# A change to a kernel

A Trainium2 kernel in raw Bass. Each change is traced through the code before it is run; then its result is given, and at the end why.

## The inputs

From the reference program:

~~~python
D_MODEL = 1024
BATCH = 1
SEQ = 128
DEPTH = 2
DEC_BATCH = 1
DEC_SEQ = 512
PAST_LEN = 128
GRID_W = 64
N_EVEN = (DEPTH + 1) // 2
N_ODD = DEPTH // 2
NORM_EPS = 1e-6
GDN_HEADS = 4
GDN_DK = 128
GDN_DV = 128
GDN_CONV_W = 5
GDN_CHUNK = 64
HY_CH = 512
HY_ORDER = 2
HY_CONV_W = 3
HY_EMB = 33
HY_BANDS = (HY_EMB - 1) // 2
HY_FILTER_HIDDEN = 64
HY_DECAY_TARGET = 1e-2
HY_SHORT_DECAY_PCT = 0.3
HY_LONG_DECAY_PCT = 1.5
GQA_HEADS = 4
GQA_KV_HEADS = 2
GQA_HEAD_DIM = 128
MLA_HEADS = 4
MLA_Q_RANK = 256
MLA_KV_RANK = 128
MLA_NOPE_DIM = 128
MLA_ROPE_DIM = 64
MLA_V_DIM = 128
ROPE_THETA = 10000.0
Q_BLOCK = 128
GDN_QK_W = GDN_HEADS * GDN_DK
GDN_W = GDN_HEADS * GDN_DV
EVEN_SPLITS = (GDN_QK_W, GDN_QK_W, GDN_W, 2 * GDN_HEADS, 2 * GDN_HEADS, GDN_W, HY_CH, HY_CH, HY_CH, HY_CH)
EVEN_IN = sum(EVEN_SPLITS)
EVEN_MIX = GDN_W + HY_CH
GQA_W = GQA_HEADS * GQA_HEAD_DIM
GQA_KV_W = GQA_KV_HEADS * GQA_HEAD_DIM
MLA_W = MLA_HEADS * MLA_V_DIM
ODD_IN = sum(ODD_SPLITS)
~~~

The reference program's inputs, by name, type and shape:

~~~text
x_prompt: float32 [1, 128, 1024]
x_sample: float32 [1, 512, 1024]
state_gdn_fwd: float32 [1, 1, 4, 128, 128]
state_gdn_bwd: float32 [1, 1, 4, 128, 128]
cache_gqa_k: float32 [1, 1, 128, 2, 128]
cache_gqa_v: float32 [1, 1, 128, 2, 128]
cache_mla_ckv: float32 [1, 1, 128, 128]
cache_mla_kpe: float32 [1, 1, 128, 64]
c: float32 [1, 1024]
c_ctx: float32 [1024]
mod_w: float32 [2, 1024, 3072]
mod_b: float32 [2, 3072]
pre_norm_g: float32 [2, 1024]
post_norm_g: float32 [2, 1024]
even_in_w: float32 [1, 1024, 4112]
gdn_conv_w: float32 [1, 5, 1536]
gdn_a_log: float32 [1, 2, 4]
gdn_dt_bias: float32 [1, 2, 4]
gdn_norm_g: float32 [1, 128]
hyena_conv_w: float32 [1, 3, 1536]
hyena_conv_b: float32 [1, 1536]
hyena_ffn_w1: float32 [1, 33, 64]
hyena_ffn_b1: float32 [1, 64]
hyena_ffn_w2: float32 [1, 64, 64]
hyena_ffn_b2: float32 [1, 64]
hyena_ffn_w3: float32 [1, 64, 2048]
hyena_sin_freq: float32 [1, 2, 64]
hyena_bias: float32 [1, 2, 512]
even_out_w: float32 [1, 1024, 1024]
odd_in_w: float32 [1, 1024, 2496]
gqa_q_norm_g: float32 [1, 128]
gqa_k_norm_g: float32 [1, 128]
mla_q_norm_g: float32 [1, 256]
mla_q_up: float32 [1, 256, 768]
mla_kv_norm_g: float32 [1, 128]
mla_kv_up: float32 [1, 128, 1024]
odd_out_w: float32 [1, 1024, 1024]
~~~

## The kernel

This version passes the check below. Parts that the changes do not touch are left out, as marked.

~~~python
import math
from contextlib import ExitStack
import numpy as np
import concourse.bass as bass
from concourse import mybir
F32 = mybir.dt.float32
I32 = mybir.dt.int32
ALU = mybir.AluOpType
ACT = mybir.ActivationFunctionType
AXX = mybir.AxisListType.X
P = 128
D = 1024
KD = D // P
LS, LP = 512, 128
NT = (LS + LP) // P
TS = LS // P
TP = TS
# ... lines 18 to 24 left out
RQ, RKV, ROPE = 256, 128, 64
# ... lines 26 to 30 left out
BASE = 16
LEVELS = [16, 32, 64]
GROUPS = [[0, 1], [2, 3, 4]]
# ... lines 34 to 37 left out
def row(which):
    return ("row%d.%d" % which, 1)
def col(which):
# ... lines 41 to 52 stand in the diff
       ("in_q0", 3), ("fft1_back", 5)] + with_two("in_q1", 10) + [
         ("in_k0", 3), ("cumsum", 1), ("tr_q", NT), ("in_k1", 3), ("in_v0", 3), ("tr_k", NT),
# ... lines 55 to 65 left out
UNITS = [("sample", 0), ("sample", 1), ("sample", 2), ("sample", 3), ("prompt", 0),
         ("sample", 4), ("sample", 5), ("sample", 6), ("sample", 7), ("prompt", 4)]
def fill_starts(fills):
    start, at = {}, 0
# ... lines 70 to 74 left out
def unit_fills(at):
    table = [None] * len(UNITS)
# ... lines 77 to 81 left out
        table[u] = dict(table[u] or {}, **{kind: at})
# ... lines 83 to 92 left out
    for n, tiles in enumerate(GROUPS):
        groups.append({"tiles": tiles, "chains": [(t, d) for t in tiles for d in range(2)], "T1": start[f"inv{n}"],
                       "levels": [start[f"inv{n}_{l}"] for l in range(len(LEVELS))]})
# ... lines 96 to 98 left out
def constants():
# ... lines 100 to 104 left out
    lvl = [(e // BASE == c // BASE).astype(f32), (e % BASE == c[:, 0:BASE]).astype(f32),
           (e // BASE % 2 == 0).astype(f32), (e // BASE % 2 == 1).astype(f32), np.zeros((P, 14), f32)]
    for d in range(2):
        for b in LEVELS:
            cols = np.arange(P).reshape(-1, 2, b)[:, d, :].reshape(1, -1)
            rows = np.arange(P)[:, None]
# ... lines 111 to 138 stand in the diff
        out["k_pos" + name] = np.ascontiguousarray(
            np.concatenate([tt, np.cos(f * wpos), -np.sin(f * wpos)], axis=-1).astype(f32)[order].T)
        deltas = np.abs(np.linspace(math.log(1e-2) / 1.5, math.log(1e-2) / 0.3, CH, dtype=f32))
        out["k_window" + name] = np.exp(-tt * deltas[None, :]).astype(f32)[order]
    pos = np.arange(LS)
    parts = []
    for width in (128, ROPE):
        r = width // 2
        half = r // 2
        inv = (10000.0 ** (-np.arange(half, dtype=f32) * 2.0 / r)).astype(f32)
        cs, sn = [], []
        for where in (pos // 64, pos % 64):
# ... lines 151 to 156 left out
def program(nc, a, out, consts):
    start = fill_starts(FILLS)
    ctx = ExitStack()
    with ctx:
# ... lines 161 to 192 left out
        phase = sb("phase", [P, 28704])
        def view(at, *shape):
            n = int(np.prod(shape))
            v = phase[:, at:at + n]
            if len(shape) == 1:
                return v
            names = "abcd"[:len(shape)]
            return v.rearrange(f"p ({' '.join(names)}) -> p {' '.join(names)}",
# ... lines 201 to 212 stand in the diff
        minus = [view(23552, NT, 512), hT[:, 4:8, :].rearrange("p k n -> p (k n)").rearrange("p (t n) -> p t n", t=NT)]
        pflat = pad[:, :, :].rearrange("p s n -> p (s n)")
# ... lines 215 to 221 stand in the diff
        rows = view(26120, 256)
        film_w = view(26376, 264)
        h2, turns, turns_f = view(26640, TOK), view(27280, TOK), view(27920, TOK)
        rows_at = {which: pflat[:, WC * (n % 2):WC * (n % 2) + WC] for n, which in enumerate(EARLY)}
        rows_at.update({which: mflat[:, (1024, 2304)[n % 2]:(1280, 2560)[n % 2]] for n, which in enumerate(LATE)})
        rows_at.update({which: mflat[:, WC * n:WC * n + WC] for n, which in enumerate(LAST)})
        YP = xreg[:, 0:NT * 512].rearrange("p (t n) -> p t n", t=NT)
        YQ = xreg[:, NT * 512:2 * NT * 512].rearrange("p (t n) -> p t n", t=NT)
# ... lines 230 to 249 left out
        TH = [H * len(g) for g in GROUPS]
# ... lines 251 to 254 left out
        part = [[pflat[:, at:at + BASE * n].rearrange("p (h c) -> p h c", h=n) for at in (576, 768)] for n in TH]
# ... lines 256 to 281 left out
        dve_step = sem("dve_step")
# ... lines 283 to 292 left out
        dft_in = sem("dft_in")
# ... lines 294 to 307 left out
        taps_ready = sem("taps_ready")
# ... lines 309 to 318 left out
        Y_ready = sem("Y_ready")
        Ysum_ready = sem("Ysum_ready")
        YQ_ready = sem("YQ_ready")
# ... lines 322 to 352 left out
        prob_ready = sem("prob_ready")
        hy_rows = [start[name] for name in ("hv0", "hv1", "hx10", "hx11", "hx20", "hx21")]
# ... lines 355 to 361 stand in the diff
            [start["hT1.%d" % min(n // 2, 2)] + (n % 2 if n < 4 else n - 4) for n in range(2 * NT)]
        inv_groups, sum_f, key_f = inverse_fills(start)
        units = unit_fills(start["att"])
        last_tr = [g["levels"][-1] + 3 * len(g["chains"]) - 1 for g in inv_groups]
        def bank(f):
            return ps[:, f % BANKS, :]
        def wait_full(eng, f):
            eng.wait_ge(bank_full[f % BANKS], f // BANKS + 1)
# ... lines 370 to 372 left out
        def wait_drained(eng, f):
            eng.wait_ge(bank_free[f % BANKS], f // BANKS + 1)
        def full(f):
            return bank_full[f % BANKS]
        def free(f):
            return bank_free[f % BANKS]
# ... lines 379 to 382 left out
        def toks(t):
            return slice(t * P, t * P + P)
        def cols(t):
            return slice(t * P, t * P + P) if t < TS else slice(CMP, CMP + P)
        def halves(ap, b):
            return ap.rearrange("p (h n two b) -> p h n two b", h=H, two=2, b=b)
        def chunk_list():
            lst = []
            mod = a["mod_w"]
            even, odd = a["even_in_w"][0], a["odd_in_w"][0]
# ... lines 393 to 436 left out
        def _(sp):
            for half in range(2):
                at = slice(64 * half, 64 * half + 64)
                sp.dma_start(film_w[at, 258:260], a["hyena_sin_freq"][0].rearrange("l c -> c l")).then_inc(film_col, 16)
# ... lines 441 to 443 left out
            sp.dma_start(r1[80:88, :], a["c"].rearrange("l (r c) -> (l r) c", c=P)).then_inc(cond_in, 16)
            sp.dma_start(r1[88:96, :], a["c_ctx"].rearrange("(r c) -> r c", c=P)).then_inc(cond_in, 16)
            def load_chunk(i):
                w, c0, n, last = chunks[i]
                if last == start["out0"] + NT - 1:
                    wait_full(sp, last_tr[-1])
                earlier = [n_ for n_ in range(i) if slot_of[n_] == slot_of[i]]
                if earlier:
                    wait_full(sp, chunks[earlier[-1]][3])
# ... lines 453 to 455 left out
            for half in range(2):
                for sign in range(2):
                    sp.dma_start(w3[64 * half:64 * half + 64, :, sign, :], w3_in[:, :, half, :]).then_inc(tap_in, 16)
            sp.dma_start(window[:, 0:TS, :], consts["k_window"].rearrange("(t p) n -> p t n", p=P)).then_inc(window_in, 16)
            sp.dma_start(window[:, TP, :], consts["k_window_p"]).then_inc(window_in, 16)
# ... lines 461 to 466 stand in the diff
            sp.dma_start(x[:, 0:TS, :], a["x_sample"][0].rearrange("(t p) d -> p t d", p=P)).then_inc(x_in, 16)
            sp.dma_start(x[:, TP, :], a["x_prompt"][0]).then_inc(x_in, 16)
            for i in range(3, len(chunks)):
                load_chunk(i)
            for t in range(NT):
                sp.wait_ge(x_ready, NT + t + 1)
                dst = out["y_sample"][0, toks(t), :] if t < TS else out["y_prompt"][0]
                sp.dma_start(dst, x[:, t, :]).then_inc(y_stored, 16)
            sp.wait_ge(y_stored, 16 * NT)
        @block.gpsimd
        def _(pool):
            steps = [0]
            def chained(ins):
                steps[0] += 1
                ins.then_inc(pool_step, 1)
                pool.wait_ge(pool_step, steps[0])
# ... lines 483 to 498 left out
            pool.dma_start(idft, consts["k_idft"].rearrange("(t p) n -> p t n", p=P)).then_inc(idft_in, 16)
            pool.dma_start(idft_p, consts["k_idft_p"].rearrange("(t p) n -> p t n", p=P)).then_inc(idft_in, 16)
            pool.dma_start(masks[:, :], consts["k_masks"]).then_inc(idft_in, 16)
# ... lines 502 to 508 left out
            def inverse_roots(dst, src, n, ready):
                chained(nc.gpsimd.tensor_scalar(src, src, 1.0 / n, EPS, ALU.mult, ALU.add))
                nc.gpsimd.tensor_tensor(dst, src, eps[:, 2:3].broadcast_to([P, src.shape[1]]), ALU.pow)\
                    .then_inc(ready, 1)
            for t in range(NT):
# ... lines 514 to 524 stand in the diff
            for n, src in enumerate((q_tm, k_tm)):
                for t in range(NT):
# ... lines 527 to 621 left out
        def _(act):
            steps = [0]
            def chained(ins):
                steps[0] += 1
                ins.then_inc(act_step, 1)
                act.wait_ge(act_step, steps[0])
            def square_x(layer, t):
                if layer == 0:
                    act.wait_ge(x_in, 32)
                else:
                    act.wait_ge(x_ready, t + 1)
                if t >= 1 or layer == 1:
                    act.wait_ge(sq_ready, NT * layer + t)
                nc.scalar.activation(sqs_l[layer], x[:, t, :], ACT.Square, accum_out=stat[:, 0, t:t + 1])\
                    .then_inc(sq_ready, 1)
# ... lines 637 to 649 left out
            def take_modulation_rows(which):
                for group in (EARLY, LATE):
                    if which in group[2:]:
                        wait_full(act, col_f[group[group.index(which) - 2]])
                f = row_f[which]
                wait_full(act, f)
                nc.scalar.activation(rows_at[which], bank(f)[:, 0:WC], ACT.Copy).then_inc(free(f), 1)
# ... lines 657 to 659 left out
            nc.scalar.activation(vec1[:, :], bank(f)[:, 0:99], ACT.Copy).then_inc(free(f), 1)
            wait_full(act, f + 1)
            nc.scalar.activation(vec2[:, :], bank(f + 1)[:, 0:108], ACT.Copy).then_inc(free(f + 1), 1)
# ... lines 663 to 669 left out
            def take_even(f, dst):
                wait_full(act, f)
                nc.scalar.activation(dst, bank(f), ACT.Copy).then_inc(free(f), 1)
            def scale_x(t):
                act.wait_ge(rstd_ready, t + 1)
                nc.scalar.activation(x[:, t, :], x[:, t, :], ACT.Copy, scale=stat[:, 1, t:t + 1])\
                    .then_inc(xn_ready, 1)
# ... lines 677 to 718 stand in the diff
                    wait_full(act, f)
                    if t == 0:
                        act.wait_ge(acol_ready, layer + 1)
                    for k in range(4):
                        c = 0 if t < TS else 1
                        ins = nc.scalar.activation(hT[:, k, toks(t)], bank(f)[:, k * P:k * P + P],
                                                   ACT.Identity, bias=modc_l[layer][:, k, c:c + 1],
                                                   scale=acol_l[layer][:, k, c:c + 1])
# ... lines 727 to 736 left out
            def take_rows(f, n, pair=()):
# ... lines 738 to 741 left out
                for m in range(2):
                    wait_full(act, f + m)
                    nc.scalar.activation(pad[:, m, 2:2 + LS], bank(f + m), ACT.Copy).then_inc(free(f + m), 1)
# ... lines 745 to 752 left out
            def take_turned(f0, dst):
                for t in range(NT):
                    wait_full(act, f0 + t)
                    nc.scalar.activation(dst[:, t, :], bank(f0 + t), ACT.Copy).then_inc(free(f0 + t), 1)
            for n in range(5):
                take_rows(hy_rows[n], n, LATE[2 * n:2 * n + 2])
                if n in (2, 4):
                    take_turned(tr_hy[n // 2 - 1], (hy_v, hy_x1)[n // 2 - 1])
            for o in range(2):
                for kt in range(2):
                    take_even(start[f"fft{o}"] + 4 * kt, YP[:, kt, :])
                    take_even(start[f"fft{o}"] + 4 * kt + 2, YQ[:, kt, :])
                if o == 0:
                    take_rows(hy_rows[5], 5)
                take_gates(hy_gates[o], 4 + 2 * o)
            take_rows(qkv_f[0], 6)
# ... lines 769 to 773 left out
            nc.scalar.activation(gsm[:, BE, :, :], ab[:, :, 8:16], ACT.Exp, scale=-1.0).then_inc(g_act, 1)
            def silu_rows(dst, n):
                for m in range(4):
                    act.wait_ge(conv_ready, n + m + 1)
                    nc.scalar.activation(dst[:, m, :], dst[:, m, :], ACT.Silu).then_inc(cm_ready, 1)
# ... lines 779 to 887 left out
            for j in range(6):
                for t in range(NT):
                    f = start["in_tm"] + NT * j + t
                    n = WC if j < 5 else RKV + ROPE
                    dst = v_all[:, t, :] if j == 3 else ztm[:, t, j - (j > 3), 0:n]
# ... lines 893 to 895 left out
            for t in range(NT):
                z = ztm[:, t, :, :].rearrange("p j c -> p (j c)")
                for n in range(8):
                    lo, w = ((n * P, P) if n < 6 else (8 * P, P) if n == 6 else (6 * P, 2 * P))
# ... lines 900 to 908 left out
            for t in range(NT + 1):
                f = start["tr_att"] + 3 * t
                if t < NT:
# ... lines 912 to 915 left out
                    for k in range(2):
                        ins = nc.scalar.activation(mqT[:, k, toks(t)], bank(f)[:, (2 + k) * P:(3 + k) * P], ACT.Copy,
                                                   scale=vec1[:, 97 + k:98 + k])
# ... lines 919 to 961 left out
            def exponentials(u):
                kind, h = UNITS[u]
                scale = (P if h < 4 else P + ROPE) ** -0.5
# ... lines 965 to 969 left out
                for g in range(4):
# ... lines 971 to 976 left out
                    ins = nc.scalar.activation(prob[u % 2][:, g, keys], bank(f)[:, g * P:g * P + P], ACT.Exp,
                                               scale=scale, bias=nmax[:, u % 2, g:g + 1],
# ... lines 979 to 996 left out
        def _(pe):
            def mm(o, l, r, first=True, last=True):
                return nc.tensor.matmul(o, l, r, start=first, stop=last)
# ... lines 1000 to 1012 left out
            def gather_modulation(which):
                f = row_f[which]
                wait_free(pe, f)
                pe.wait_ge(scond_ready, 2)
                i = chunk_of[f]
                wait_chunk(pe, i)
                for k in range(KD):
                    q = 32 * (k % 4)
                    ins = nc.tensor.matmul(bank(f)[q:q + 32, 0:WC], scond[:, k, :], wchunk(i)[:, k, :],
                                           start=k < 4, stop=k >= 4, tile_position=(0, q))
                ins.then_inc(full(f), 1)
            def turn_modulation(which):
                f = col_f[which]
                wait_free(pe, f)
                wait_drained(pe, row_f[which])
                for m in range(2):
                    ins = nc.tensor.transpose(bank(f)[:, m * P:m * P + P], rows_at[which][:, m * P:m * P + P], idn)
                ins.then_inc(full(f), 1)
# ... lines 1031 to 1051 left out
            for o in range(2):
                for t in range(NT):
                    for s in range(2):
                        f = start[f"filt{o}"] + 2 * t + s
                        wait_free(pe, f)
                        mm(bank(f), h2[:, toks(t)], w3[:, o, s, :]).then_inc(full(f), 1)
                if o == 0:
                    gather_modulation((0, 0))
            turn_modulation((0, 0))
            gather_modulation((0, 1))
            gather_modulation((0, 2))
# ... lines 1063 to 1094 stand in the diff
                        for which in {0: LAST[0:2], 1: LAST[2:3], 2: LAST[3:4]}.get(t, ()):
                            gather_modulation(which)
# ... lines 1097 to 1106 left out
            def project_cm(f, pair=()):
# ... lines 1108 to 1110 left out
                for m in range(2):
# ... lines 1112 to 1115 left out
                    if waiting:
                        turn_modulation(waiting.pop())
                    if m == 0 and pair:
                        gather_modulation(pair[0])
                        waiting.append(pair[0])
# ... lines 1121 to 1126 left out
                if pair:
                    gather_modulation(pair[1])
                    waiting.append(pair[1])
# ... lines 1130 to 1133 left out
                ins.then_inc(full(f), 1)
            turn_x(0, lambda t: x[:, t, :])
# ... lines 1136 to 1143 stand in the diff
                    turn4(tr_hy[n] + t, lambda m: cm[:, n, m, parity_cols(t)])
            for n in range(3):
# ... lines 1146 to 1149 left out
            turn_modulation(waiting.pop())
            turn_hyena(1)
            for o in range(2):
                f = start[f"fft{o}"]
                if o == 0:
# ... lines 1155 to 1167 stand in the diff
                    mm(bank(f), dft_p[:, s * P:s * P + P], hy_v[:, TP, :]).then_inc(full(f), 1)
                    f += 1
                if o == 0:
                    project_cm(hy_rows[5])
                project_cm(hy_gates[o])
                if o == 1:
# ... lines 1174 to 1189 stand in the diff
                    wait_free(pe, f)
                    for k in range(2):
                        ins = mm(bank(f), idft_p[:, k, :], Yp[k], k == 0, k == 1)
# ... lines 1193 to 1196 left out
                    for t in range(NT):
                        for k in range(KD):
# ... lines 1199 to 1210 stand in the diff
                    wait_free(pe, f)
                    for m in range(4):
                        for k in range(2):
                            ins = mm(bank(f)[:, m * P:m * P + P], Yp[k][:, m * P:m * P + P], idft_p[:, k, :],
# ... lines 1215 to 1304 left out
            for i, s in enumerate(SCAN):
                fs = start["scan"] + 10 * i
# ... lines 1307 to 1505 left out
        def _(dve):
            steps = [0]
            def chained(ins):
                steps[0] += 1
                ins.then_inc(dve_step, 1)
                dve.wait_ge(dve_step, steps[0])
            tt, ts, stt = nc.vector.tensor_tensor, nc.vector.tensor_scalar, nc.vector.scalar_tensor_tensor
            def heads(ap):
                return ap.rearrange("p (h c) -> p h c", h=H)
            def mark(ins):
                steps[0] += 1
                ins.then_inc(dve_step, 1)
                return steps[0]
            two_pi = 2.0 * math.pi
            hi = float(np.float32(np.round(two_pi * 1024) / 1024))
            lo = two_pi - hi
# ... lines 1522 to 1539 left out
            def take_modulation(which):
                layer, j = which
                f = col_f[which]
                to = modc_l[layer][:, 2 * j:2 * j + 2, :]
                wait_full(dve, f)
                nc.vector.tensor_reduce(to, bank(f)[:, 0:2 * P].rearrange("p (m q c) -> p m c q", m=2, q=4)[:, :, 0:2, :],
                                        AXX, ALU.add).then_inc(free(f), 1)
                wait_drained(dve, f)
                tt(to, to, vec1[:, 24 * layer + 2 * j:24 * layer + 2 * j + 2].unsqueeze(2).broadcast_to([P, 2, 2]),
                   ALU.add).then_inc(mod_ready, 1)
                modulated.append(which)
                dve.wait_ge(mod_ready, len(modulated))
            modulated = []
            dve.wait_ge(window_in, 16 * 3)
            for o in range(2):
                for t in range(NT):
# ... lines 1556 to 1561 left out
                    if t in (0, TP):
                        wait_drained(dve, f)
                        tt(pl[0:1, :], pl[0:1, :], skip_rows[0:1, CH * o:CH * (o + 1)], ALU.add)\
                            .then_inc(taps_ready, 1)
            take_modulation((0, 0))
            def scale_factors(layer):
                stt(acol_l[layer][:, :, :], modc_l[layer][:, 8:16, :], 1.0,
                    vec1[:, 48 + 8 * layer:56 + 8 * layer].unsqueeze(2).broadcast_to([P, KD, 2]),
                    ALU.add, ALU.mult).then_inc(acol_ready, 1)
            def gate_factors(layer):
# ... lines 1572 to 1602 stand in the diff
                for t in range(NT):
                    f = turned_f[layer][2 * t + 1]
# ... lines 1605 to 1612 left out
            def convolve(f, width, w0, b0, dst, m0):
                wait_drained(dve, f + 2)
                for m in range(2):
                    o = dst[:, m0 + m, :]
                    for j in range(width):
# ... lines 1618 to 1625 left out
                        else:
                            stt(o, src, w, o, ALU.mult, ALU.add).then_inc(conv_ready, 1)
# ... lines 1628 to 1630 left out
            for n in range(5):
                if n >= 1:
                    take_modulation(LATE[2 * n - 1])
                if n == 4:
                    scale_factors(1)
# ... lines 1636 to 1679 stand in the diff
                dve.wait_ge(Y_ready, 3 * o + 3)
                if o == 0:
                    convolve_hyena(5)
                f = start[f"fft{o}_back"]
                if o == 0:
                    for t in range(NT):
                        wait_full(dve, f)
                        tt(hy_v[:, t, :], bank(f), hy_x1[:, t, :], ALU.mult).then_inc(free(f), 1)
                        f += 1
                    f = start["ab"]
                    wait_full(dve, f)
# ... lines 1691 to 1718 left out
            def sum_heads(n):
                for t in range(NT):
                    i = NT * n + t
                    dve.wait_ge(sq2_ready, i + 1)
                    dst = stat[:, 0, 4 * t:4 * t + 4] if n == 0 else gsm[:, T3, t, 0:4]
# ... lines 1724 to 1769 left out
            def invert_blocks(n):
                tiles, th = GROUPS[n], TH[n]
# ... lines 1772 to 1782 left out
                done = [mark(ins)] * 2
# ... lines 1784 to 1806 left out
            def merge_level(g, l):
                chains, nch = g["chains"], len(g["chains"])
                fl, b = g["levels"][l], LEVELS[l]
                for m, (t, d) in enumerate(chains):
                    wait_full(dve, fl + m)
                    at = 160 + 64 * (len(LEVELS) * d + l)
# ... lines 1813 to 1846 left out
            for i, s in enumerate(SCAN):
                if i == 1:
                    dve.wait_ge(state_in, 32)
                fs = start["scan"] + 10 * i
# ... lines 1851 to 2024 left out
    arrays, ins, outs, tables = {}, {}, {}, {}
# ... lines 2026 to 2028 left out
        ins[name] = nc.dram_tensor(f"in_{name}", v.shape, mybir.dt.from_np(v.dtype), kind="ExternalInput").ap()
# ... lines 2030 to 2037 left out
~~~

## The check

Each version is built for the chip and then run in the instruction-level simulator with its race detector on. The run must end, and the outputs must be finite and agree with the reference within bounds. A version can fail by a data race, a semaphore race, a deadlock, NaN or inf, wrong values, a read of memory that it has not written, or a refusal by the build. The simulator fills memory that was never written with NaN and refuses most reads of bytes that still belong to an earlier tile.

## Change 1, to the kernel above

~~~diff
--- before.py
+++ after.py
@@ -41,12 +41,12 @@
     return ("col%d.%d" % which, 1)
 def with_two(name, n):
     return [(name, 3), row(LATE[n]), col(LATE[n]), row(LATE[n + 1]), col(LATE[n + 1])]
-SPEC_PAIRS = [("spec%d" % n, 2) for n in range(12)]
+SPEC_PAIRS = [("spec%d" % n, 2) for n in range(10)]
 FILLS = [("film", 2), ("vectors", 2), ("film2", 2), ("filt0", 2 * NT), row((0, 0)), ("filt1", 2 * NT),
          col((0, 0)), row((0, 1)), row((0, 2))] \
     + SPEC_PAIRS[0:2] + [col((0, 1)), col((0, 2)), row((0, 3))] + SPEC_PAIRS[2:4] + [col((0, 3)), row((0, 4))] \
-    + SPEC_PAIRS[4:6] + [col((0, 4)), row((0, 5))] + SPEC_PAIRS[6:8] + [col((0, 5)), row((0, 6))] \
-    + SPEC_PAIRS[8:10] + [col((0, 6)), row((0, 7))] + SPEC_PAIRS[10:12] + [col((0, 7))] \
+    + SPEC_PAIRS[4:6] + [col((0, 4)), row((0, 5))] + SPEC_PAIRS[6:7] + [col((0, 5)), row((0, 6))] \
+    + SPEC_PAIRS[7:9] + [col((0, 6)), row((0, 7))] + SPEC_PAIRS[9:10] + [col((0, 7))] \
     + [("hT0", 2 * NT)] + with_two("hv0", 0) + with_two("hv1", 2) + with_two("hx10", 4) + [("tr_hv", NT)] \
     + with_two("hx11", 6) + with_two("hx20", 8) \
     + [("tr_hx", NT), ("fft0", 10), ("hx21", 3), ("hg0", 3), ("fft0_back", 5), ("ab", 1), ("fft1", 10), ("hg1", 3),
@@ -111,28 +111,20 @@
             lvl.append(((rows // (2 * b) == cols // (2 * b)) & ((rows // b) % 2 == 1 - d)).astype(f32))
     out["k_levels"] = np.concatenate(lvl, axis=1)
     n = LS
-    times = np.concatenate([np.arange(0, n, 2), np.arange(1, n, 2)])
-    k = np.arange(n // 2)
-    ang = 2 * np.pi * ((times[:, None] * k[None, :]) % (2 * n)) / (2 * n)
+    times = np.concatenate([np.arange(r, n, 4) for r in range(4)])
+    half = np.arange(P) + 0.5
+    ang = 2 * np.pi * ((times[:, None] * half[None, :]) % (2 * n)) / (2 * n)
     fc, fs = np.cos(ang), np.sin(ang)
-    middle = np.pi * (times % 4) / 2
-    fs[:, 0] = np.where(times % 2 == 0, np.cos(middle), np.sin(middle))
-    out["k_dft"] = np.round(np.concatenate([fc, fs], axis=1), 15).astype(f32)
-    wgt = np.full((n // 2, 1), 1.0 / n)
-    sin_wgt = wgt.copy()
-    wgt[0] = 0.5 / n
-    out["k_idft"] = np.round(np.concatenate([fc.T * wgt, fs.T * sin_wgt], axis=0), 18).astype(f32)
+    out["k_dft"] = np.concatenate([fc, fs], axis=1).astype(f32)
+    out["k_dneg"] = np.concatenate([-fs[3 * P:], -fc[3 * P:]], axis=1).astype(f32)
+    out["k_idft"] = np.concatenate([fc.T / n, fs.T / n], axis=0).astype(f32)
     for name, n in (("", LS), ("_p", LP)):
         order = times if n == LS else np.arange(n)
         if n == LP:
-            k, t = np.arange(n), np.arange(n)
-            ang = 2 * np.pi * ((t[:, None] * k[None, :]) % (2 * n)) / (2 * n)
+            ang = 2 * np.pi * ((np.arange(n)[:, None] * half[None, :]) % (2 * n)) / (2 * n)
             fc, fs = np.cos(ang), np.sin(ang)
-            fs[:, 0] = 1.0 - 2.0 * (t % 2)
             out["k_dft_p"] = np.concatenate([fc, fs], axis=1).astype(f32)
-            wgt = np.full((n, 1), 2.0 / (2 * n))
-            wgt[0] = 1.0 / (2 * n)
-            out["k_idft_p"] = np.concatenate([fc.T * wgt, fs.T * wgt], axis=0).astype(f32)
+            out["k_idft_p"] = np.concatenate([fc.T / n, fs.T / n], axis=0).astype(f32)
         tt = np.linspace(0.0, 1.0, n, dtype=f32)[:, None]
         wpos = (f32(2.0 * math.pi) * np.arange(n, dtype=f32)[:, None] / f32(n)).astype(f32)
         f = np.linspace(1e-4, 15, 16, dtype=f32)[None, :]
@@ -201,12 +193,10 @@
                                **{k: s for k, s in zip(names, shape)})
         x = xreg[:, 0:NT * D].rearrange("p (t d) -> p t d", t=NT)
         cm = xreg[:, :].rearrange("p (s m c) -> p s m c", s=2, m=4)
-        dft, idft = view(0, 4, 512), view(2048, 4, 512)
-        dft_p, idft_p = view(4096, 256), view(4352, 2, 128)
+        dft, dneg, idft = view(0, 4, 256), view(1024, 256), view(1280, 2, 512)
+        dft_p, idft_p = view(2304, 256), view(2560, 2, 128)
         specP = [view(4608 + 7168 * o, NT, 512) for o in range(2)]
         specQ = [view(4608 + 7168 * o + 2560, NT, 512) for o in range(2)]
-        specX = [view(4608 + 7168 * o + 5120, 3, 512) for o in range(2)]
-        mid_sin = [view(4608 + 7168 * o + 6656, 512) for o in range(2)]
         Ydiff = view(18944, 4, 512)
         hy_v, hy_x1, hy_x2 = view(20992, NT, 512), view(23552, NT, 512), view(26112, 4, CMW)
         plus = [view(20992, NT, 512), hT[:, 0:4, :].rearrange("p k n -> p (k n)").rearrange("p (t n) -> p t n", t=NT)]
@@ -215,7 +205,6 @@
         mflat = mix[:, :, :].rearrange("p k n -> p (k n)")
         sqs = pflat[:, 0:D]
         sqs_l = [mflat[:, 0:D], sqs]
-        mid_rows = mflat[:, 1280:2304].rearrange("p (s n) -> p s n", s=2)
         window = mflat[:, 0:NT * 512].rearrange("p (t n) -> p t n", t=NT)
         w3 = mflat[:, 2560:2560 + 2048].rearrange("p (o s c) -> p o s c", o=2, s=2)
         pos_rows, skip_rows = view(18944, TOK), view(19584, 1024)
@@ -355,7 +344,7 @@
         hy_gates = [start["hg0"], start["hg1"]]
         tr_hy = [start["tr_hv"], start["tr_hx"]]
         qkv_f = [start[f"in_{c}{j}"] for c in "qkv" for j in range(2)]
-        spec_f = [[start["spec%d" % (6 * o + j // 2)] + j % 2 for j in range(12)] for o in range(2)]
+        spec_f = [[start["spec%d" % (5 * o + j // 2)] + j % 2 for j in range(10)] for o in range(2)]
         row_f = {which: start[row(which)[0]] for which in EARLY + LATE + LAST}
         col_f = {which: start[col(which)[0]] for which in EARLY + LATE + LAST}
         turned_f = [start["hT0"] + n for n in range(2 * NT)], \
@@ -461,6 +450,7 @@
             sp.dma_start(skip_rows[0:1, :], a["hyena_bias"].rearrange("l o c -> l (o c)")).then_inc(window_in, 16)
             load_chunk(0)
             sp.dma_start(dft, consts["k_dft"].rearrange("(t p) n -> p t n", p=P)).then_inc(dft_in, 16)
+            sp.dma_start(dneg, consts["k_dneg"]).then_inc(dft_in, 16)
             sp.dma_start(dft_p, consts["k_dft_p"]).then_inc(dft_in, 16)
             load_chunk(1)
             load_chunk(2)
@@ -514,11 +504,13 @@
                 pool.wait_ge(sq_ready, t + 1)
                 inverse_roots(stat[:, 1, t:t + 1], stat[:, 0, t:t + 1], D, rstd_ready)
             for o in range(2):
-                for kt in range(2):
-                    pool.wait_ge(Y_ready, 3 * o + kt + 1)
-                    lo_, hi_ = YQ[:, kt, :], YQ[:, 2 + kt, :]
-                    chained(nc.gpsimd.tensor_tensor(Ydiff[:, 2 + kt, :], lo_, hi_, ALU.subtract))
-                    nc.gpsimd.tensor_tensor(lo_, lo_, hi_, ALU.add).then_inc(YQ_ready, 1)
+                pool.wait_ge(Y_ready, 3 * o + 2)
+                U4 = Ydiff[:, 2:4, :]
+                chained(nc.gpsimd.tensor_tensor(U4, YQ[:, 0:2, :], YQ[:, 2:4, :], ALU.subtract))
+                nc.gpsimd.tensor_tensor(YQ[:, 0:2, :], YQ[:, 0:2, :], YQ[:, 2:4, :], ALU.add).then_inc(YQ_ready, 1)
+                pool.wait_ge(YQ_ready, 2 * o + 1)
+                chained(nc.gpsimd.tensor_tensor(YQ[:, 2, :], U4[:, 0, :], U4[:, 1, :], ALU.subtract))
+                nc.gpsimd.tensor_tensor(YQ[:, 3, :], U4[:, 0, :], U4[:, 1, :], ALU.add).then_inc(YQ_ready, 1)
             wait_full(pool, start["fft1_back"] + 4)
             pool.wait_ge(hy_done, 5)
             pool.dma_start(levels, consts["k_levels"]).then_inc(gdn_in, 16)
@@ -677,42 +669,27 @@
             act.wait_ge(taps_ready, 4)
             for o in range(2):
                 take_even(spec_f[o][0], specP[o][:, 0, :])
+                if o == 1:
+                    take_modulation_rows((0, 5))
                 take_even(spec_f[o][2], specQ[o][:, 0, :])
-                take_modulation_rows((0, (3, 6)[o]))
-                if o == 1:
-                    scale_x(2)
-                take_even(spec_f[o][4], specP[o][:, 1, :])
                 if o == 0:
+                    take_modulation_rows((0, 3))
                     square_x(0, 0)
                     square_x(0, 1)
-                take_even(spec_f[o][6], specQ[o][:, 1, :])
-                take_modulation_rows((0, (4, 7)[o]))
-                if o == 0:
-                    for t in (2, 3, 4):
-                        square_x(0, t)
+                    take_modulation_rows((0, 4))
                 else:
-                    scale_x(3)
-                for j in range(8, 10):
-                    f = spec_f[o][j]
-                    wait_full(act, f)
-                    nc.scalar.activation((specP, specQ)[j - 8][o][:, TP, :], bank(f), ACT.Copy).then_inc(free(f), 1)
-                for j in (1, 3, 8, 9):
-                    wait_drained(act, spec_f[o][j])
-                for n, t in enumerate((0, 2, TP)):
-                    chained(nc.scalar.activation(specX[o][:, n, :], specP[o][:, t, :], ACT.Copy))
-                    nc.scalar.mul(specQ[o][0:1, t, :], specQ[o][0:1, t, :], 0.0)
-                for j, tiles, scale in ((10, (0, 1), 0.5), (11, (2,), 1.0)):
-                    f = spec_f[o][j]
-                    wait_full(act, f)
-                    for t in tiles:
-                        ins = nc.scalar.activation(specX[o][0:1, t, :], bank(f)[0:1, :], ACT.Copy, scale=scale)
-                    ins.then_inc(free(f), 1)
-                if o == 0:
-                    take_modulation_rows((0, 5))
+                    take_modulation_rows((0, 6))
                     scale_x(0)
                     scale_x(1)
-                else:
-                    scale_x(4)
+                    scale_x(2)
+                    take_modulation_rows((0, 7))
+                for s, dst in enumerate((specP, specQ)):
+                    take_even(spec_f[o][8 + s], dst[o][:, TP, :])
+                for t in (2, 3, 4):
+                    if o == 0:
+                        square_x(0, t)
+                    elif t > 2:
+                        scale_x(t)
             def modulate_x(layer, tiles):
                 for t in tiles:
                     f = turned_f[layer][2 * t]
@@ -1063,32 +1040,30 @@
             def spectrum(o, j):
                 f = spec_f[o][j]
                 wait_free(pe, f)
-                if j < 8:
-                    kt, part, odd = j // 4, (j % 4) // 2, j % 2
-                    taps = (plus, minus)[part][o]
-                    for k in range(2):
-                        ins = mm(bank(f), dft[:, 2 * odd + k, part * 256 + kt * P:part * 256 + kt * P + P],
-                                 taps[:, 2 * odd + k, :], k == 0, k == 1)
-                elif j < 10:
-                    ins = mm(bank(f), dft_p[:, (j % 2) * P:(j % 2) * P + P], (plus, minus)[j % 2][o][:, TP, :])
-                elif j == 10:
-                    for k in range(2):
-                        ins = mm(bank(f)[0:1, :], dft[:, k, 256:257], plus[o][:, k, :], k == 0, k == 1)
-                else:
-                    ins = mm(bank(f)[0:1, :], dft_p[:, P:P + 1], plus[o][:, TP, :])
+                p, m = plus[o], minus[o]
+                cos, sin = [dft[:, r, 0:P] for r in range(4)], [dft[:, r, P:2 * P] for r in range(4)]
+                parts = [[(cos[0], p[:, 0, :])], [(cos[2], p[:, 2, :])],
+                         [(sin[0], m[:, 0, :])], [(sin[2], m[:, 2, :])],
+                         [(cos[1], p[:, 1, :]), (cos[3], p[:, 3, :])],
+                         [(sin[1], p[:, 1, :]), (dneg[:, 0:P], p[:, 3, :])],
+                         [(sin[1], m[:, 1, :]), (sin[3], m[:, 3, :])],
+                         [(cos[1], m[:, 1, :]), (dneg[:, P:2 * P], m[:, 3, :])],
+                         [(dft_p[:, 0:P], p[:, TP, :])], [(dft_p[:, P:2 * P], m[:, TP, :])]][j]
+                for n, (table, taps) in enumerate(parts):
+                    ins = mm(bank(f), table, taps, n == 0, n == len(parts) - 1)
                 ins.then_inc(full(f), 1)
-            pe.wait_ge(dft_in, 32)
+            pe.wait_ge(dft_in, 48)
             pe.wait_ge(const_ok, 1)
-            for n in range(12):
-                pe.wait_ge(taps_ready, 2 * (2 * n // 12 + 1))
-                spectrum(2 * n // 12, 2 * n % 12)
-                spectrum(2 * n // 12, 2 * n % 12 + 1)
-                if n == 1:
-                    turn_modulation((0, 1))
-                if n % 2 == 1:
-                    turn_modulation((0, 2 + n // 2))
-                    if n < 11:
-                        gather_modulation((0, 3 + n // 2))
+            turned_after = {1: (1, 2), 3: (3,), 5: (4,), 6: (5,), 8: (6,), 9: (7,)}
+            gathered_after = {1: 3, 3: 4, 5: 5, 6: 6, 8: 7}
+            for n in range(10):
+                pe.wait_ge(taps_ready, 2 * (n // 5 + 1))
+                spectrum(n // 5, 2 * (n % 5))
+                spectrum(n // 5, 2 * (n % 5) + 1)
+                for j in turned_after.get(n, ()):
+                    turn_modulation((0, j))
+                if n in gathered_after:
+                    gather_modulation((0, gathered_after[n]))
             def turn_x(layer, src):
                 for t in range(NT):
                     if layer == 1:
@@ -1136,8 +1111,7 @@
             for f in turned_f[0][-2:]:
                 wait_drained(pe, f)
             def parity_cols(t):
-                at = 2 * P * (t % 2) + t // 2
-                return slice(at, at + 2 * P - 1, 2) if t < TS else cols(t)
+                return slice(t, LS, 4) if t < TS else cols(t)
             def turn_hyena(n):
                 pe.wait_ge(conv_ready, 4 * n + 4)
                 for t in range(NT):
@@ -1155,13 +1129,9 @@
                     wait_drained(pe, tr_hy[0] + NT - 1)
                 else:
                     wait_drained(pe, f - 1)
-                for j in range(8):
-                    kt, part, odd = j // 4, (j % 4) // 2, j % 2
+                for part, r in ((0, 0), (0, 2), (0, 1), (0, 3), (1, 1), (1, 3), (1, 0), (1, 2)):
                     wait_free(pe, f)
-                    for k in range(2):
-                        ins = mm(bank(f), dft[:, 2 * odd + k, part * 256 + kt * P:part * 256 + kt * P + P],
-                                 hy_v[:, 2 * odd + k, :], k == 0, k == 1)
-                    ins.then_inc(full(f), 1)
+                    mm(bank(f), dft[:, r, part * P:part * P + P], hy_v[:, r, :]).then_inc(full(f), 1)
                     f += 1
                 for s in range(2):
                     wait_free(pe, f)
@@ -1174,16 +1144,16 @@
                     project_cm(qkv_f[0])
                 f = start[f"fft{o}_back"]
                 pe.wait_ge(idft_in, 48)
-                pe.wait_ge(Ysum_ready, o + 1)
-                pe.wait_ge(YQ_ready, 2 * (o + 1))
-                Y = [[YP[:, 0, :], YP[:, 1, :], Ydiff[:, 2, :], Ydiff[:, 3, :]],
-                     [Ydiff[:, 0, :], Ydiff[:, 1, :], YQ[:, 0, :], YQ[:, 1, :]]]
+                Yc = [YP[:, 2, :], YP[:, 0, :], YP[:, 3, :], YP[:, 1, :]]
+                Ys = [YQ[:, 2, :], Ydiff[:, 2, :], YQ[:, 3, :], Ydiff[:, 3, :]]
                 Yp = [YP[:, TP, :], YQ[:, TP, :]]
+                pe.wait_ge(YQ_ready, 2 * o + 2)
                 if o == 0:
-                    for t in range(TS):
+                    for r in (0, 2, 1, 3):
+                        pe.wait_ge(Ysum_ready, 1 + r % 2)
                         wait_free(pe, f)
-                        for k in range(4):
-                            ins = mm(bank(f), idft[:, k, toks(t)], Y[t // 2][k], k == 0, k == 3)
+                        for k, part in enumerate((Yc, Ys)):
+                            ins = mm(bank(f), idft[:, k, toks(r)], part[r], k == 0, k == 1)
                         ins.then_inc(full(f), 1)
                         f += 1
                     pe.wait_ge(Y_ready, 3)
@@ -1199,12 +1169,13 @@
                             ins = mm(bank(f)[:, 16 * t:16 * t + 16], hT[:, k, toks(t)], abw[:, k, :], k == 0, k == KD - 1)
                     ins.then_inc(full(f), 1)
                 else:
+                    pe.wait_ge(Ysum_ready, 4)
                     for m in range(4):
                         wait_free(pe, f)
-                        for odd in range(2):
-                            for k in range(4):
-                                ins = mm(bank(f)[:, odd:LS:2], Y[odd][k][:, m * P:m * P + P],
-                                         idft[:, k, odd * 256:odd * 256 + 256], k == 0, k == 3)
+                        for r in (0, 2, 1, 3):
+                            for k, part in enumerate((Yc, Ys)):
+                                ins = mm(bank(f)[:, r:LS:4], part[r][:, m * P:m * P + P], idft[:, k, toks(r)],
+                                         k == 0, k == 1)
                         ins.then_inc(full(f), 1)
                         f += 1
                     pe.wait_ge(Y_ready, 6)
@@ -1572,31 +1543,38 @@
                 tt(gcol_l[layer][:, :, :], modc_l[layer][:, 16:24, :],
                    vec1[:, 64 + 8 * layer:72 + 8 * layer].unsqueeze(2).broadcast_to([P, KD, 2]),
                    ALU.mult).then_inc(acol_ready, 1)
-            def take_spectra(fs, p, q, mid=None):
-                e_p, o_p, e_q, o_q = fs
-                wait_drained(dve, e_p)
-                wait_full(dve, o_p)
-                p_high = mark(tt(p[:, 1, :], p[:, 0, :], bank(o_p), ALU.subtract))
-                wait_drained(dve, e_q)
-                wait_full(dve, o_q)
-                q_high = mark(tt(q[:, 1, :], bank(o_q), q[:, 0, :], ALU.subtract))
-                if mid is not None:
-                    ts(mid[0:1, :], bank(o_q)[0:1, :], 0.5, None, ALU.mult)
-                dve.wait_ge(dve_step, p_high)
-                tt(p[:, 0, :], p[:, 0, :], bank(o_p), ALU.add).then_inc(free(o_p), 1)
-                dve.wait_ge(dve_step, q_high)
-                tt(q[:, 0, :], q[:, 0, :], bank(o_q), ALU.add).then_inc(free(o_q), 1)
-            def pair(tiles, kt):
-                return tiles[:, kt:kt + 3:2, :]
-            for n in range(12):
-                if n in (1, 3, 7, 9):
-                    o, kt = n // 6, (n % 6) // 2
-                    take_spectra(spec_f[o][4 * kt:4 * kt + 4], pair(specP[o], kt), pair(specQ[o], kt),
-                                 mid_sin[o] if kt == 0 else None)
-                if n == 1:
-                    take_modulation((0, 1))
-                if n % 2 == 1:
-                    take_modulation((0, 2 + n // 2))
+            def split_pairs(pairs):
+                low = []
+                for first, second, lo, hi, swap in pairs:
+                    if first is not None:
+                        wait_drained(dve, first)
+                    wait_full(dve, second)
+                    a, b = (bank(second), lo) if swap else (lo, bank(second))
+                    low.append(mark(tt(hi, a, b, ALU.subtract)))
+                for (first, second, lo, hi, swap), done in zip(pairs, low):
+                    dve.wait_ge(dve_step, done)
+                    ins = tt(lo, lo, bank(second), ALU.add)
+                    ins.then_inc(free(second), 1)
+            def even_spectra(o):
+                fs, p, q = spec_f[o], specP[o], specQ[o]
+                split_pairs([(fs[0], fs[1], p[:, 0, :], p[:, 1, :], False),
+                             (fs[2], fs[3], q[:, 0, :], q[:, 1, :], True)])
+                for f in (fs[1], fs[3]):
+                    wait_drained(dve, f)
+            def odd_spectra(o):
+                fs, p, q = spec_f[o], specP[o], specQ[o]
+                split_pairs([(None, fs[4], p[:, 0, :], p[:, 2, :], False),
+                             (None, fs[5], p[:, 1, :], p[:, 3, :], False)])
+                split_pairs([(None, fs[6], q[:, 0, :], q[:, 2, :], True),
+                             (None, fs[7], q[:, 1, :], q[:, 3, :], True)])
+            columns_after = {1: (1, 2), 3: (3,), 5: (4,), 6: (5,), 8: (6,), 9: (7,)}
+            for n in range(10):
+                if n in (1, 6):
+                    even_spectra(n // 5)
+                elif n in (3, 8):
+                    odd_spectra(n // 5)
+                for j in columns_after.get(n, ()):
+                    take_modulation((0, j))
             scale_factors(0)
             nc.vector.memset(pad[:, :, :], 0.0).then_inc(pad_zero, 1)
             def modulate_x(layer):
@@ -1636,44 +1614,58 @@
                 take_modulation(LATE[2 * n])
                 convolve_hyena(n)
             take_modulation(LATE[9])
-            wait_drained(dve, spec_f[1][11])
+            wait_drained(dve, spec_f[1][7])
+            wait_drained(dve, spec_f[1][9])
             s0, s1 = mflat[:, 0:512], mflat[:, 512:1024]
             for o in range(2):
                 f = start[f"fft{o}"]
                 if o == 0:
                     wait_drained(dve, tr_hy[1] + NT - 1)
-                for kt in range(2):
-                    p, q = pair(YP, kt), pair(YQ, kt)
-                    sp_, sq_ = pair(specP[o], kt), pair(specQ[o], kt)
-                    hx = specX[o][:, 0:2, :] if kt == 0 else sp_
+                side_p, side_q = Ydiff[:, 0:2, :], Ydiff[:, 2:4, :]
+                split_pairs([(f, f + 1, YP[:, 0, :], YP[:, 1, :], False),
+                             (f + 2, f + 3, side_p[:, 0, :], YQ[:, 1, :], False)])
+                split_pairs([(f + 4, f + 5, YQ[:, 0, :], side_p[:, 1, :], False),
+                             (f + 6, f + 7, side_q[:, 0, :], side_q[:, 1, :], True)])
+                for n in (1, 3, 5, 7):
+                    wait_drained(dve, f + n)
+                f += 8
+                lower, upper = slice(0, 2), slice(2, 4)
+                p_far = mark(tt(YP[:, upper, :], YP[:, lower, :], side_p, ALU.subtract))
+                q_far = mark(tt(YQ[:, upper, :], YQ[:, lower, :], side_q, ALU.subtract))
+                dve.wait_ge(dve_step, p_far)
+                tt(YP[:, lower, :], YP[:, lower, :], side_p, ALU.add)
+                dve.wait_ge(dve_step, q_far)
+                chained(tt(YQ[:, lower, :], YQ[:, lower, :], side_q, ALU.add))
+                for half in (upper, lower):
+                    p, q = YP[:, half, :], YQ[:, half, :]
+                    real, imag = specP[o][:, half, :], specQ[o][:, half, :]
                     p_sq = mflat[:, 0:1024].rearrange("p (s n) -> p s n", s=2)
-                    q_sq = Ydiff[:, 0:2, :]
-                    take_spectra([f, f + 1, f + 2, f + 3], p, q)
-                    wait_drained(dve, f + 3)
-                    tt(p_sq, p, sq_, ALU.mult)
-                    if kt == 0:
-                        for n in range(2):
-                            tt(mid_rows[0:1, n, :], q[0:1, 1 - n, :], mid_sin[o][0:1, :], ALU.mult)
-                    chained(tt(q_sq, q, sq_, ALU.mult))
-                    tt(q, q, hx, ALU.mult)
-                    chained(tt(p, p, sp_, ALU.mult))
+                    q_sq = side_p
+                    tt(p_sq, p, imag, ALU.mult)
+                    chained(tt(q_sq, q, imag, ALU.mult))
+                    tt(q, q, real, ALU.mult)
+                    chained(tt(p, p, real, ALU.mult))
                     tt(p, p, q_sq, ALU.subtract)
-                    ins = tt(q, q, p_sq, ALU.add)
-                    if kt == 0:
-                        chained(ins)
-                        tt(q[0:1, 0, :], q[0:1, 0, :], mid_rows[0:1, 0, :], ALU.subtract)
-                        ins = tt(q[0:1, 1, :], q[0:1, 1, :], mid_rows[0:1, 1, :], ALU.add)
-                    ins.then_inc(Y_ready, 1)
-                    dve.wait_ge(Y_ready, 3 * o + kt + 1)
-                    f += 4
-                chained(tt(Ydiff[:, 0:2, :], YP[:, 0:2, :], YP[:, 2:4, :], ALU.subtract))
-                tt(YP[:, 0:2, :], YP[:, 0:2, :], YP[:, 2:4, :], ALU.add).then_inc(Ysum_ready, 1)
+                    tt(q, q, p_sq, ALU.add).then_inc(Y_ready, 1)
+                    dve.wait_ge(Y_ready, 3 * o + (1 if half is upper else 2))
+                U1, U2, U3 = YP[:, 0:2, :], Ydiff[:, 0:2, :], YQ[:, 0:2, :]
+                chained(tt(U2, YP[:, lower, :], YP[:, upper, :], ALU.subtract))
+                chained(tt(U1, YP[:, lower, :], YP[:, upper, :], ALU.add))
+                tt(YP[:, 2, :], U1[:, 0, :], U1[:, 1, :], ALU.add)
+                tt(YP[:, 3, :], U1[:, 0, :], U1[:, 1, :], ALU.subtract).then_inc(Ysum_ready, 1)
+                dve.wait_ge(Ysum_ready, 2 * o + 1)
+                dve.wait_ge(YQ_ready, 2 * o + 1)
+                tt(YP[:, 0, :], U2[:, 0, :], U3[:, 1, :], ALU.add)
+                tt(YP[:, 1, :], U2[:, 0, :], U3[:, 1, :], ALU.subtract)
+                dve.wait_ge(YQ_ready, 2 * o + 2)
+                tt(Ydiff[:, 2, :], U3[:, 0, :], U2[:, 1, :], ALU.add)
+                tt(Ydiff[:, 3, :], U3[:, 0, :], U2[:, 1, :], ALU.subtract).then_inc(Ysum_ready, 1)
                 wait_full(dve, f)
                 tt(YP[:, TP, :], bank(f), specP[o][:, TP, :], ALU.mult)
                 tt(YQ[:, TP, :], bank(f), specQ[o][:, TP, :], ALU.mult).then_inc(free(f), 1)
                 wait_full(dve, f + 1)
                 tt(s0, bank(f + 1), specQ[o][:, TP, :], ALU.mult)
-                tt(s1, bank(f + 1), specX[o][:, 2, :], ALU.mult).then_inc(free(f + 1), 1)
+                tt(s1, bank(f + 1), specP[o][:, TP, :], ALU.mult).then_inc(free(f + 1), 1)
                 wait_drained(dve, f + 1)
                 tt(YP[:, TP, :], YP[:, TP, :], s0, ALU.subtract)
                 tt(YQ[:, TP, :], YQ[:, TP, :], s1, ALU.add).then_inc(Y_ready, 1)
~~~

### Trace

1. The hunks in order:
 - `SPEC_PAIRS` shrinks from 12 pairs to 10, and FILLS is regrouped.
 - `constants()` gets half-integer frequencies, times ordered by residue mod 4, a new `k_dneg`, and smaller `k_dft` and `k_idft`.
 - The views `dft`, `dneg`, `idft`, `dft_p` and `idft_p` are repacked. `specX`, `mid_sin` and `mid_rows` go.
 - `spec_f` has 10 entries per order.
 - SP gains a DMA of `dneg` on `dft_in`.
 - Pool's fold of YQ and Ydiff is rewritten (`Y_ready`, `YQ_ready`).
 - ACT's spectrum section is reordered.
 - PE gets a new `spectrum`, new turn/gather tables, the stride-4 `parity_cols`, eight single-matmul forward fills, and a new inverse.
 - DVE gets `split_pairs`, `even_spectra` and `odd_spectra`, and a new forward combine, product and fold.

2. Fill order. FILLS lists spec0-1, col1, col2, row3, spec2-3, col3, row4, spec4-5, col4, row5, spec6, col5, row6, spec7-8, col6, row7, spec9, col7. PE's tables turn 1 and 2 and gather 3 at n=1, turn 3 and gather 4 at n=3, 4/5 at n=5, 5/6 at n=6, 6/7 at n=8, and turn 7 at n=9. These agree. Each spec fill has one drain: ACT takes j=0, 2, 8, 9 and DVE takes 1, 3, 4, 5, 6, 7. ACT takes row5 between spec5 and spec6, matching FILLS. No order inversion within one bank appears.

3. Tables. `k_dft` is [512,256], giving 4x256 = 1024 columns. `dneg` ends at 1280, `idft` (2x512) at 2304, `dft_p` at 2560 and `idft_p` at 2816, below 4608. The three DMAs on `dft_in` give 48, which is what `pe.wait_ge(dft_in, 48)` asks. `half` is still the 128-entry array when `n == LP` uses it, because `half = r // 2` comes later.

4. Filter spectrum. Write C_r and S_r for the cosine and sine sums over residue r. Tile 0 should be C0+C2+C1+C3, tile 1 (pi/2 minus the angle) C0-C2+S1-S3, tile 2 C0+C2-C1-C3, and tile 3 C0-C2-S1+S3. `even_spectra` makes p0 and p1 from C0 and C2, and `odd_spectra` adds and subtracts part 4 (C1+C3) and part 5 (S1-S3, through `dneg`). On the sine side q1 = S2-S0+C1-C3 and q3 = C1-C3-(S2-S0), both correct. Negacyclic aliasing at distance 2n stays outside outputs 0..n-1, and weight 1/n is right. The reads of p0 and p1 in `odd_spectra` follow `wait_drained` on fs[1] and fs[3].

5. Inverse. For r=0 the cosine coefficient is the sum of all four real parts, YP[2]. For r=1 it is YP0-YP2 plus YQ1+YQ3, which is U2[0]+U3[1], stored in YP[0]. The sine parts for r=0 and r=2 are U4[0]-U4[1] and U4[0]+U4[1]. `Yc` and `Ys` select these slots. In the fold DVE writes Ydiff[:,2:4] only after `YQ_ready` 2*o+2, and Pool's last readers of U4 are one chained instruction and the one carrying that increment. The fold closes.

6. Forward transform. PE issues (0,0),(0,2),(0,1),(0,3),(1,1),(1,3),(1,0),(1,2). So f holds C0, f+1 C2, f+2 C1, f+3 C3, f+4 S1, f+5 S3, f+6 S0, f+7 S2. DVE names these homes for the first members: f in YP[0], f+2 in `side_p[:, 0, :]` = Ydiff[0], f+4 in YQ[0], f+6 in `side_q[:, 0, :]` = Ydiff[2]. Who puts them there?

7. The ACT loop is printed and no hunk touches it: `take_even(start[f"fft{o}"] + 4 * kt, YP[:, kt, :])` and `take_even(start[f"fft{o}"] + 4 * kt + 2, YQ[:, kt, :])`. For kt=0, f goes to YP[0] and f+2 to YQ[0]. For kt=1, f+4 goes to YP[1] and f+6 to YQ[1]. Only the first destination agrees with DVE.

8. First trip, o=0. DVE's first pair waits for f drained and f+1 full, then writes YP[1] as C0-C2. ACT waits only for f+4 full, then copies that bank into the same YP[1]. Could bank reuse order them? Fill f+4 needs the drain of an earlier occupant of its bank. With adjacent fills in different banks, that occupant is older than f+1, and f+1's drain comes later in DVE's low half. ACT's earlier copies do not wait on DVE. PE does not wait on f+1's drain before f+4 either. Nothing orders the two writes.

9. The same happens for YQ[1]: DVE's second pair writes its difference there after f+3 full, and ACT copies f+6 into it. DVE's later `wait_drained` on f+4 and f+6 comes after its own writes, so it cannot order them. If ACT lands last, C0-C2 is overwritten by S1.

10. Ydiff[:,0,:] is also read as `lo` of the second pair. No printed line of the new code writes C1 there before this read. Its columns 18944..19456 lie under the old `pos_rows`, and Ydiff[2] partly under `skip_rows`, whose printed DMA writes row 0 only. How many partitions `pos_rows` filled is in lines left out. Those bytes are leftovers or the NaN fill, and the version is wrong either way.

11. Product and prompt parts. `p_sq` and `q_sq` are chained before p and q are overwritten. The prompt tile uses fills f+8 and f+9 after `f += 8`, and s0 and s1 reuse mflat after `Ysum_ready` waits. Nothing further appears.

12. Ranking. The arithmetic is sound, but ACT's landing slots were not moved to match. From printed lines, the ACT and DVE writes of YP[1] and YQ[1] are unordered on every schedule, a certain race. The stale read of Ydiff[0] may come a little earlier in time; if its bytes were all written, wrong values would follow. The forecast is a failure, most likely reported as a data race on YP[1].

Verdict before the run: it fails with a data race (chance of passing: 3 in 100).

### Result

The version read memory that it had not written, or went out of bounds.

~~~text
RuntimeError: Attempt to read data for sbuf tensor phase (id: 34) accessed memory that's partially uninitialized
~~~

## Trying a fix

Steps 7 and 10 found it: `phase` in the message holds `Ydiff`, whose slots 0 and 2 ACT's old `take_even` destinations never fill. ACT must supply them. Same slip in the drain: PE issues `r in (0, 2, 1, 3)`, while DVE's `hy_v[:, t, :]` loop takes `range(NT)`.

~~~diff
--- before.py
+++ after.py
@@ -737,7 +737,6 @@
                     take_turned(tr_hy[n // 2 - 1], (hy_v, hy_x1)[n // 2 - 1])
             for o in range(2):
-                for kt in range(2):
-                    take_even(start[f"fft{o}"] + 4 * kt, YP[:, kt, :])
-                    take_even(start[f"fft{o}"] + 4 * kt + 2, YQ[:, kt, :])
+                for n, dst in enumerate((YP[:, 0, :], Ydiff[:, 0, :], YQ[:, 0, :], Ydiff[:, 2, :])):
+                    take_even(start[f"fft{o}"] + 2 * n, dst)
                 if o == 0:
                     take_rows(hy_rows[5], 5)
@@ -1675,5 +1674,5 @@
                 f = start[f"fft{o}_back"]
                 if o == 0:
-                    for t in range(NT):
+                    for t in (0, 2, 1, 3, TP):
                         wait_full(dve, f)
                         tt(hy_v[:, t, :], bank(f), hy_x1[:, t, :], ALU.mult).then_inc(free(f), 1)
~~~

Each even fill now lands where `split_pairs` reads it after `wait_drained`, and ACT no longer touches `YP[:, 1, :]` or `YQ[:, 1, :]`. Drain counts and fill order stay. In the second order ACT's writes to `Ydiff` follow the drain of `ab`, so the earlier readers are done. The reordered drain pairs each residue with its own `hy_x1` tile. The remaining risk is an overlap or an ordering in lines left out. Chance of passing: 84 in 100.

The patched version passed the check.

The pass bears out the two edits together; neither was run alone, and the patched version was not run on a chip. The patch cures the fault: four copies go to the buffers that DVE reads, and the drain follows PE's residue order. No wait is added and no part of the change is given up. The printed lines show no further place to mend.

## Why change 1 failed

The message names only `phase`; the slot comes from the printed lines. The rule for the first fault: a buffer that an in-place pair reads as `lo` must already hold the pair's first operand; for a pair that names a first fill, it is the buffer that this fill's copier wrote. Before the change, `take_spectra` worked on `pair(YP, kt)` and `pair(YQ, kt)`, whose first slots were exactly ACT's `YP[:, kt, :]` and `YQ[:, kt, :]`. On a chip, not run, the stale bytes would be combined and give wrong values.

The rule for the second fault: a drain carries no label, so its tile index must follow the order in which PE issues the fills. Before the change, PE ran `for t in range(TS)` and DVE's `range(NT)` matched it. With PE at 0, 2, 1, 3, the old drain would have put residue 2 times `hy_x1[:, 1, :]` into `hy_v[:, 1, :]`, and residue 1 into tile 2. All of that is written memory, so only the output comparison could show it. No message reports this second fault; it is read from the printed code.

The trace in hindsight. Steps 6, 7 and 10 found the mismatch and the unwritten `Ydiff[:, 0, :]`. Step 12 ranked it wrongly, calling the YP[1] race "certain" and putting it first. The faulty read needs only f+2 drained and f+3 full; ACT's conflicting copy into YP[1] needs the later fill f+4. That pointed to the read as the likelier first report. The two writes do look unordered in the printed lines, but the run reported no race; the patched version removes the conflict, since ACT's transform copies no longer write YP[1] or YQ[1].

No step visited the consumer of `fft0_back`. Step 5 checked the coefficients and the semaphores of the fold, but not the order in which DVE drains the fills, so "Nothing further appears" in step 11 and "The arithmetic is sound" in step 12 claimed too much. Step 10 also made a small slip: `Ydiff[:, 2, :]`, columns 19968 to 20480, lies wholly within the columns of `skip_rows`, not partly. For o=1 PE places residues by stride within one bank, so the order of residues there does not matter to the drain.

To carry over. When a change reorders fills or moves their landing buffers, pair each fill's producer, copier and consumer by index and by buffer, including loops no hunk touches. To rank a missing write against a race it causes, compare the fill each side waits for.
